# A change to a kernel

A Trainium2 kernel in raw Bass. Each change is traced through the code before it is run; then its result is given, and at the end why.

## The inputs

From the reference program:

~~~python
D_MODEL = 1024
BATCH = 1
SEQ = 256
DEPTH = 2
D_GROUP = D_MODEL // 4
HEAD_DIM = 64
N_GROUP_HEADS = D_GROUP // HEAD_DIM
RWKV_LORA_DECAY = 64
RWKV_LORA_AAA = 64
RWKV_LORA_GATE = 128
RWKV_LN_EPS = 64e-5
DILATED_PATTERNS = ((128, 1), (512, 4), (2048, 16))
MLA_Q_RANK = D_MODEL // 4
MLA_KV_RANK = D_MODEL // 8
MLA_NOPE_DIM = 64
MLA_ROPE_DIM = 32
MLA_V_DIM = D_GROUP // N_GROUP_HEADS
HGRN_CHUNK = 16
D_FF = 2816
N_EXPERTS = 8
TOP_K = 2
D_FF_EXPERT = 3584
ROPE_THETA = 10000.0
RMS_EPS = 1e-6
ATTN_BLOCK = 128
NEG_INF = -1e30
RWKV_COLS = (D_GROUP, D_GROUP, D_GROUP, RWKV_LORA_DECAY, RWKV_LORA_AAA, RWKV_LORA_GATE)
N_RWKV_COLS = sum(RWKV_COLS)
N_DIL_COLS = 3 * D_GROUP
MLA_COLS = (MLA_Q_RANK, MLA_KV_RANK, MLA_ROPE_DIM)
N_MLA_COLS = sum(MLA_COLS)
N_HGRN_COLS = 4 * D_GROUP
MIXER_COLS = (N_RWKV_COLS, N_DIL_COLS, N_MLA_COLS, N_HGRN_COLS)
N_IN_COLS = sum(MIXER_COLS)
N_DENSE_LAYERS = (DEPTH + 1) // 2
N_MOE_LAYERS = DEPTH // 2
~~~

The reference program's inputs, by name, type and shape:

~~~text
x: float32 [1, 256, 1024]
positions: int32 [1, 256]
mix_norm: float32 [2, 1024]
w_in: float32 [2, 1024, 3232]
w_out: float32 [2, 1024, 1024]
rwkv_mu: float32 [2, 1024]
rwkv_w0: float32 [2, 256]
rwkv_w2: float32 [2, 64, 256]
rwkv_a0: float32 [2, 256]
rwkv_a2: float32 [2, 64, 256]
rwkv_g2: float32 [2, 128, 256]
rwkv_k_k: float32 [2, 256]
rwkv_k_a: float32 [2, 256]
rwkv_r_k: float32 [2, 256]
rwkv_ln_w: float32 [2, 256]
rwkv_ln_b: float32 [2, 256]
mla_q_norm: float32 [2, 256]
mla_w_uq: float32 [2, 256, 384]
mla_kv_norm: float32 [2, 128]
mla_w_ukv: float32 [2, 128, 512]
hgrn_lb_logits: float32 [2, 256]
hgrn_g_norm: float32 [2, 256]
ffn_norm: float32 [2, 1024]
ffn_w1: float32 [1, 1024, 2816]
ffn_w3: float32 [1, 1024, 2816]
ffn_w2: float32 [1, 2816, 1024]
moe_router: float32 [1, 1024, 8]
moe_w1: float32 [1, 8, 1024, 3584]
moe_w3: float32 [1, 8, 1024, 3584]
moe_w2: float32 [1, 8, 3584, 1024]
final_norm: float32 [1024]
~~~

## The kernel

This version passes the check below. Parts that the changes do not touch are left out, as marked.

~~~python
from contextlib import ExitStack
import numpy as np
import concourse.bass as bass
from concourse import mybir
F32 = mybir.dt.float32
F32R = mybir.dt.float32r
I32 = mybir.dt.int32
U32 = mybir.dt.uint32
BF16 = mybir.dt.bfloat16
ALU = mybir.AluOpType
ACT = mybir.ActivationFunctionType
AX = mybir.AxisListType
P = 128
D = 1024
T = 256
DEPTH = 2
KT = D // P
TT = T // P
G = D // 4
GT = G // P
HD = 64
NH = G // HD
NM = NH * TT
UQ = 96
# ... lines 25 to 32 stand in the diff
NEG = -1e30
ROUND = 1.5 * 2.0 ** 23
TURN = (6.28125, 0.0019340515136718750, 1.2556659146e-06)
LEVELS = 7
# ... lines 37 to 43 left out
J_R, J_K, J_V, J_X, J_HQ, J_HF, J_HI, J_HG, J_DQ, J_DK, J_DV, J_CQ, J_CKV, J_KR = \
# ... lines 45 to 59 left out
NPAR = _at + KT
# ... lines 61 to 68 left out
def constants():
    c = np.zeros((P, NCONST), np.float32)
    def put(name, a):
        at, n = CCOL[name]
# ... lines 73 to 91 left out
        half = 1 << l
# ... lines 93 to 113 left out
def block_constants():
    i = np.arange(P)[:, None] % H
    q = np.arange(H)[None, :]
    parts = [i < q, i == q]
    for l in range(BLOCKS):
        half = 1 << l
        parts.append((i // (2 * half) == q // (2 * half)) & ((i // half) % 2 == 0) & ((q // half) % 2 == 1))
    return np.ascontiguousarray(np.concatenate(parts, 1).astype(np.float32))
def program(nc, A, out):
    ctx = ExitStack()
    with ctx:
        mixer = ExitStack()
        def sb(name, shape, dt=F32, where=ctx):
            return where.enter_context(nc.sbuf_tensor(name, shape, dt))
# ... lines 128 to 130 left out
        def sem(name):
            if name not in sems:
                sems[name] = ctx.enter_context(nc.semaphore(name))
            return sems[name]
        ring = sb("ring", [P, RING_M, KT, T])
        const = sb("const", [P, NCONST])
        par = sb("par", [P, NPAR])
# ... lines 138 to 146 left out
        xT = sb("xT", [P, KT, T])
# ... lines 148 to 151 left out
        wide = sb("wide", [P, KT, T])
        rstd = sb("rstd", [P, 2, T])
        xh = sb("xh", [P, KT, T], F32R)
# ... lines 155 to 160 stand in the diff
        kap, rha = (mx_sb(n, [P, GT, T]) for n in ("kap", "rha"))
        st = mx_sb("st", [P, GT, HD])
        fac = mx_sb("fac", [P, 2 * GT])
# ... lines 164 to 211 left out
        gh = sb("gh", [P, 2, T], F32R)
        gl = sb("gl", [P, 2, T], F32R)
        silu = sb("silu", [P, 2, T])
        gate = sb("gate", [P, 2, T])
        yj = sb("yj", [P, D])
        sel = sb("sel", [P, TT, C])
        hit = sb("hit", [P, 2, TT, C])
        fin = trig[:].rearrange("p a t -> p (a t)")
        rt = sb("rt", [P, T])
        jt = sb("jt", [P, 2 * MAXJOBS], I32)
# ... lines 222 to 227 stand in the diff
            return const[0:rows, at:at + n]
        def lvl(l):
            at = CCOL["lv"][0] + l * P
            return const[:, at:at + P]
        def later(ap, e):
            half = 1 << (e - 1)
            if len(ap.shape) == 2:
                return ap.rearrange("p (b h i) -> p b h i", h=2, i=half)[:, :, 1]
            return ap.rearrange("p a (b h i) -> p a b h i", h=2, i=half)[:, :, :, 1]
        def prm(name, layer, j, lo=0, hi=P):
            at, n = PCOL[name]
# ... lines 239 to 245 left out
        CH_D, CH_E = FF // P, FE // P
        PAIRS_D, PAIRS_E = CH_D // 2, CH_E // 2
        def last_unit(s):
            return max(u for u in range(LU) if u % RING_M == s)
        def own(eng, chain):
            count = {}
            def settle(ins, sig=chain):
                ins.then_inc(sem(sig), 1)
                count[sig] = count.get(sig, 0) + 1
                eng.wait_ge(sem(sig), count[sig])
# ... lines 256 to 268 left out
        class Run:
# ... lines 270 to 275 left out
            def up(self, m, part):
                if isinstance(m, int) and m == 0:
                    if self.follows and part == 0:
                        return self.stages - 1, 3
                    return self.stages + part, part
                return self.stages + 3 * m - 1 + part, (2, 0)[part]
# ... lines 282 to 290 left out
            def item(self, m):
                return self.items + self.parts * m
            def last_split(self, slot):
                return 1 + max(i for i in range(3 * self.pairs) if ORDER[i % SLOTS] == slot)
        dense = Run(PAIRS_D, False, 0, 0, 0, lambda s: before(1, s))
# ... lines 296 to 301 stand in the diff
            stage, buf = run.up(m, part)
            pe.wait_ge(sem("w_split"), stage + 1)
# ... lines 304 to 323 stand in the diff
            pe.wait_ge(sem("g_split"), run.before_pairs + m + 1)
            w = [b[:, buf].rearrange("p (a n) -> p a n", a=2) for b in (wh, wl)]
            for o in range(2 if run.moe else KT):
# ... lines 327 to 333 stand in the diff
                            ins = nc.tensor.matmul(bank[2 + o // 2][:, o % 2 * T:(o % 2 + 1) * T],
                                                   w[b][:, a, o * P:(o + 1) * P], g[:, a],
                                                   start=first and o % 2 == a == b == 0 and g is gh, stop=False,
                                                   skip_group_check=True)
                if last and not run.moe and o % 2 and o < KT - 1:
                    ins.then_inc(sem("acc_ready"), 1)
                if last and run.moe and not followed and o == 0:
                    ins.then_inc(sem("acc_ready"), 1)
            ins.then_inc(sem("stage_used"), 1)
# ... lines 343 to 348 stand in the diff
                pe_down(pe, run, m - 1, first=first)
            n = run.pairs - 1
            if run.moe:
# ... lines 352 to 365 left out
        def split_high(act, run, i, buf, used=None):
# ... lines 367 to 370 left out
            nc.scalar.activation(wh[:, buf], flat_slot(slot), ACT.Copy).then_inc(sem("w_high"), 1)
        def split_low(dve, run, i, buf, used=None):
# ... lines 373 to 375 left out
        def splitter(eng, fn, run):
            def up(m, part):
                early = run.follows and m == part == 0
                i = -1 if early else part if m == 0 else 3 * m - 1 + part
                fn(eng, run, i, run.up(m, part)[1], run.stages - 3 * run.pairs + 1 if early else None)
            def down(m, last=False, followed=False):
                i = 3 * run.pairs - 1 + followed if last else 3 * m + 4
                fn(eng, run, i, run.down(m, last, followed)[1], run.used() - 3 if followed else None)
# ... lines 384 to 393 stand in the diff
                    act.wait_ge(sem("scaled"), run.item(m) + item + 1)
                    nc.scalar.activation(silu[:, item], silu[:, item], ACT.Silu, bias=cst("zero")
                                         ).then_inc(sem("silu_done"), 1)
# ... lines 397 to 407 stand in the diff
        def act_start(act, run):
# ... lines 409 to 432 stand in the diff
            for item in range(run.parts):
                dve.wait_ge(sem("stage_used"), run.up(m, 1)[0] + 1)
                wait(dve, "g_split", run.before_pairs + m)
                b = up_bank(run, par, item)
                nc.vector.tensor_tensor(silu[:, item], b[:, 0:T], rstd[:, 1], ALU.mult)
                nc.vector.tensor_tensor(gate[:, item], b[:, T:2 * T], rstd[:, 1], ALU.mult).then_inc(sem("scaled"), 1)
        def dve_gate(dve, run, m, par):
            for item in range(run.parts):
                if not run.moe:
                    dve.wait_ge(sem("silu_done"), run.item(m) + item + 1)
                    nc.vector.tensor_tensor(gate[:, item], gate[:, item], silu[:, item], ALU.mult).then_inc(sem("gated"), 1)
# ... lines 444 to 454 stand in the diff
            if not run.moe:
# ... lines 456 to 483 stand in the diff
        def pe_ffn_dense(pe, norm):
            pe.wait_ge(sem("x_split"), x_before(0, 2) + 1)
# ... lines 486 to 491 left out
            pe_down(pe, dense, PAIRS_D - 1, True)
        def x_before(layer, i):
            return 2 * (3 * layer + i)
        def act_split_x(act, norm, halves=(0, 1)):
            for half in halves:
                hv = slice(4 * half, 4 * half + 4)
                if norm is not None:
                    act.wait_ge(sem("hT_ready"), norm * KT + 4 * half + 4)
                nc.scalar.activation(xh[:, hv], hT[:, hv], ACT.Copy).then_inc(sem("x_high"), 1)
# ... lines 501 to 505 left out
        def dve_split_x(dve, n, halves=(0, 1)):
            for half in halves:
                hv = slice(4 * half, 4 * half + 4)
# ... lines 509 to 511 left out
        def dve_ffn_dense(dve, tt_):
# ... lines 513 to 516 left out
            for u in range(NO):
                if u < NO - 1:
                    dve.wait_ge(sem("acc_ready"), u + 1)
                else:
                    dve.wait_ge(sem("stage_used"), 3 * PAIRS_D)
# ... lines 522 to 539 left out
        def pe_unit_half(pe, layer, u, part, o, lhs_is_weight):
            pe.wait_ge(sem("unit_split"), 2 * (layer * NU + u) + part + 1)
            groups = unit_columns(u) // P if lhs_is_weight else TT
            for c in range(groups):
                for k in range(4):
                    for n, (a, b) in enumerate(((0, 0), (0, 1), (1, 0))):
                        x, w = (xh, xl)[a][:, 4 * part + k], (mh, ml)[b][:, part, k]
                        l, r = (w[:, c * P:(c + 1) * P], x) if lhs_is_weight else (x[:, c * P:(c + 1) * P], w)
                        ins = nc.tensor.matmul(o[:, c * T:(c + 1) * T], l, r, start=part == c == k == n == 0,
# ... lines 549 to 572 left out
        def pe_out(o, q, i, k, c, start, stop):
            for n, (a, b) in enumerate(((0, 0), (0, 1), (1, 0))):
                ins = nc.tensor.matmul(o[:, c * T:(c + 1) * T], (oh, ol)[b][:, q % 2, i, c * P:(c + 1) * P],
                                       (xh, xl)[a][:, k], start=start and n == 0, stop=stop and n == 2,
                                       skip_group_check=True)
            return ins
        def pe_out_half(pe, layer, q):
            pe.wait_ge(sem("x_split"), x_before(layer, 1) + 1)
            pe.wait_ge(sem("out_split"), 2 * NO * layer + q + 1)
            for c in range(2):
                for i in range(4):
                    ins = pe_out(bank[2 + q], q, i, 4 * (i // 2) + 2 + i % 2, c, c == i == 0, False)
            ins.then_inc(sem("out_used"), 1)
        def pe_out_pair(pe, layer, q, last, beside=None):
            pe.wait_ge(sem("out_split"), 2 * NO * layer + q + 1)
            _, units = out_source(q)
            for at, u in sorted(enumerate(units), key=lambda x: x[1]):
                for c in range(2):
                    for i in range(2):
                        ins = pe_out(bank[2 + u], q, 2 * at + i, 4 * last + i, c, False, last and i == 1)
                if last or u % 2:
                    ins.then_inc(sem("out_used"), 1)
# ... lines 595 to 604 left out
        def R(name, i=0, n=None):
            at, w = rtc[name]
            return rt[:, at + i:at + (w if n is None else i + n)]
        def choice(name):
            return R(name).rearrange("p (t i) -> p i t", i=2)
        def jobs_of(eng):
            eng.wait_ge(sem("jobs_ready"), 1)
            return eng.value_load(jt[0:1, MAXJOBS:MAXJOBS + 1], min_val=1, max_val=MAXJOBS - 1)
        def last_job(eng):
# ... lines 614 to 627 stand in the diff
        def pe_moe(pe, mm, turn):
            pe.wait_ge(sem("small_in"), 64)
            for k in range(KT):
                pe.wait_ge(sem("hT_ready"), 2 * KT + k + 1)
                for tt in range(TT):
                    ins = nc.tensor.matmul(bank[6][:, tt * NE:(tt + 1) * NE], hT[:, k, tt * P:(tt + 1) * P], router[:, k],
                                           start=k == tt == 0, stop=k == KT - 1, skip_group_check=True)
            ins.then_inc(sem("logits_ready"), 1)
# ... lines 636 to 653 left out
            def gather_first():
                spin(4, 2)
                pe.wait_ge(sem("sel_built"), 1)
                for half in range(2):
                    for d in range(4):
                        for tt in range(TT):
                            k = 4 * half + d
                            mm(bank[5 + half][:, d * C:(d + 1) * C], hrows()[:, tt, k * P:(k + 1) * P], sel[:, tt],
                               tt == 0, tt == 1, "gathered" if d == 3 and tt else None)
            def gather(j):
                pe.wait_ge(sem("x_loaded"), 16 * j)
# ... lines 665 to 672 stand in the diff
            spin(4, 2)
            pe.wait_ge(sem("xm_copied"), 4)
            pe.wait_ge(sem("x_split"), x_before(1, 2) + 2)
            pe_up(pe, run, 0, 0, 0)
            pe_up(pe, run, 0, 0, 1)
            pe_steps(pe, run)
# ... lines 679 to 684 stand in the diff
                pe_up(pe, nxt, 0, 0, 0)
                pe.wait_ge(sem("x_split"), x_before(1, 2) + 2 * j + 2)
                pe_up(pe, nxt, 0, 0, 1)
# ... lines 688 to 696 stand in the diff
                for low in range(2):
                    for tt in range(TT):
                        nc.tensor.matmul(bank[LAST_BANKS[tt][half]][:], placed(tt), y_part(low, half), start=low == 0, stop=low == 1,
                                         skip_group_check=True).then_inc(sem("rows_scattered"), 1)
        def act_moe(act, copy, f):
            for b in range(4):
                act.wait_ge(sem("h_turned"), b + 1)
                copy(hrows()[:, :, b * T:(b + 1) * T], bank[b][:].rearrange("p (a t) -> p a t", a=TT), "h_copied")
            for b in range(4):
                act.wait_ge(sem("xm_turned"), b + 1)
                copy(xtok()[:, :, b * T:(b + 1) * T], bank[b][:].rearrange("p (a t) -> p a t", a=TT), "xm_copied")
            act.wait_ge(sem("gate_logit"), 1)
            f(R("e"), R("e"), ACT.Exp, "gate_exp")
            def gathered(j):
# ... lines 711 to 723 stand in the diff
            act_steps(act, job(0))
            n_jobs = jobs_of(act)
            with act.Fori(1, n_jobs) as j:
                run, nxt = job(j - 1), job(j, True)
                up, down = act_split(act, nxt)
                up(0, 0)
                act_end_a(act, run, True)
                act_gated_high(act, run, last)
                gathered(j)
# ... lines 733 to 735 left out
                act_start(act, nxt)
                act_steps(act, nxt)
            j = last_job(act)
            run = job(j)
# ... lines 740 to 746 stand in the diff
                    act.wait_ge(sem("acc_ready"), NO)
                else:
                    act.wait_ge(sem("stage_used"), run.used())
                nc.scalar.activation(y_part(0, half), acc_half(half), ACT.Copy
                                     ).then_inc(sem("last_high"), 1)
            for tt in range(TT):
                act.wait_ge(sem("rows_added"), tt + 1)
                f(hrows()[:, tt], xtok()[:, tt], ACT.Square, accum=ssq[:, tt:tt + 1])
                f(ssq[:, tt:tt + 1], ssq[:, tt:tt + 1], ACT.Sqrt, "std_ready", 1.0 / D, cst("eps_rms"))
        def dve_moe(dve, settle, tt_, ts, stt, recip):
# ... lines 757 to 784 left out
            ts(R("start"), R("start"), float(C), None, ALU.mult)
            def by_tile(name):
                return R(name).rearrange("p (t e) -> p t e", e=NE)
            tt_(by_tile("pos"), by_tile("pos"), R("start").unsqueeze(1).broadcast_to([P, TT, NE]), ALU.add)
            for i, oh in enumerate(("oh1", "oh2")):
                tt_(R("tmp"), R(oh), R("pos"), ALU.mult)
                settle(nc.vector.tensor_reduce(choice("slot")[:, i], by_tile("tmp"), AX.X, ALU.add))
            settle(nc.vector.tensor_copy(sidx[:], R("slot")), "slots_ready")
            def gathered(j):
# ... lines 794 to 804 stand in the diff
            iota16 = cst("iota")[:, 0:MAXJOBS]
            ts(R("job", 0, MAXJOBS), iota16, R("cum", 0, 1), None, ALU.is_ge)
            for e in range(1, NE):
                stt(R("job", 0, MAXJOBS), iota16, R("cum", e, 1), R("job", 0, MAXJOBS), ALU.is_ge, ALU.add)
            settle(nc.vector.tensor_copy(R("job", MAXJOBS, 1), R("cum", NE - 1, 1)))
            ts(R("job", MAXJOBS + 1, 1), R("cum", NE - 1, 1), -1.0, None, ALU.add)
            settle(nc.vector.tensor_copy(jt[:, 0:MAXJOBS + 2], R("job")), "jobs_ready")
            gathered(0)
            dve_start(dve, job(0))
            ts(R("tmp", 0, 1), R("job", MAXJOBS + 1, 1), -float(C), None, ALU.mult)
# ... lines 815 to 821 stand in the diff
            tt_(R("tmp", 4, 4), R("tmp", 4, 4), R("gate"), ALU.mult)
            tt_(R("tmp", 8, TT), in_last[:, 0], in_last[:, 1], ALU.add)
            dve_steps(dve, job(0))
            n_jobs = jobs_of(dve)
# ... lines 826 to 831 stand in the diff
                dve_gated_low(dve, run, last)
                gathered(j)
                up(0, 1)
# ... lines 835 to 841 stand in the diff
            run = job(j)
            dve_end_a(dve, run)
            dve_gated_low(dve, run, last)
            for half in range(2):
# ... lines 846 to 853 stand in the diff
                    x = xtok()[:, tt, half * 512:(half + 1) * 512]
                    stt(x, bank[LAST_BANKS[tt][half]][:], R("tmp", 8 + tt, 1), x, ALU.mult, ALU.add,
                        "rows_added" if half else "dve_chain")
            for tt in range(TT):
                dve.wait_ge(sem("std_ready"), 2 * DEPTH + tt + 1)
# ... lines 859 to 865 stand in the diff
                for i in range(2):
                    pool.indirect_dma_start(job_x, bass.IndirectOffsetOnAxis(ap=sidx[:, 2 * tt + i:2 * tt + i + 1], axis=0),
# ... lines 868 to 898 stand in the diff
                sp.dma_start(dst, src).then_inc(sem(f"w_ready{slot}"), 16)
            def mixer_unit(layer, u):
# ... lines 901 to 957 left out
        def _(pool):
            settle = own(pool, "pool_chain")
            pool.dma_start(posi, A["positions"].broadcast_to([P, T])).then_inc(sem("pos_in"), 16)
            pool.wait_ge(sem("w_ready2"), 16)
            pool.dma_start(lora[0:HD], A["rwkv_w2"].rearrange("l r g -> r l g")).then_inc(sem("small_in"), 16)
            pool.dma_start(lora[HD:P], A["rwkv_a2"].rearrange("l r g -> r l g")).then_inc(sem("small_in"), 16)
            pool.dma_start(g2[:], A["rwkv_g2"].rearrange("l r g -> r l g")).then_inc(sem("small_in"), 16)
            pool.dma_start(router[:], A["moe_router"][0].rearrange("(k p) e -> p k e", p=P)
                           ).then_inc(sem("small_in"), 16)
# ... lines 967 to 973 left out
            for layer in range(DEPTH):
# ... lines 975 to 992 left out
                for l in range(LEVELS + 1):
# ... lines 994 to 1009 left out
                    nxt = hend[:, GT * T - 2 * nb:GT * T - nb]
                    e1 = ev[:, :, 0:1].broadcast_to([P, nb, half])
                    e2 = ev[:, :, 1:2].broadcast_to([P, nb, half])
# ... lines 1013 to 1015 left out
                    settle(nc.gpsimd.tensor_tensor(nxt, ev[:, :, 0], ev[:, :, 1], ALU.mult))
                    settle(nc.gpsimd.tensor_copy(kn[:, :, 1], ko[:, :, 1]), "hgrn_level")
                    ends = nxt
                if layer == 0:
# ... lines 1020 to 1026 stand in the diff
                    for half in range(2):
                        if l > 1:
                            pool.wait_ge(sem("mx_ready"), 12 * layer + 2 * (l - 2) + half + 1)
                        hv = slice(4 * half, 4 * half + 4)
                        settle(nc.gpsimd.tensor_tensor(mtd[:, hv], atd[:, hv], over(blocks[:, 2 + l], 4), ALU.mult),
# ... lines 1032 to 1034 left out
        def _(pe):
            def mm(o, l, r, start=True, stop=True, sig=None):
                ins = nc.tensor.matmul(o, l, r, start=start, stop=stop)
                if sig:
                    ins.then_inc(sem(sig), 1)
            def turn(o, i, rows=P, sig=None):
                ins = nc.tensor.transpose(o, i, cst("id")[0:rows, 0:rows])
                if sig:
                    ins.then_inc(sem(sig), 1)
# ... lines 1044 to 1062 left out
            def unit(layer, u, parts=(0, 1)):
# ... lines 1064 to 1071 left out
                for part in parts:
                    if u == 0:
                        pe.wait_ge(sem("x_split"), x_before(layer, 0) + part + 1)
                    ins = pe_unit_half(pe, layer, u, part, bank[b], not token_major)
                    if part == 0:
                        ins.then_inc(sem("half_used"), 1)
                if 1 not in parts:
                    return
                if u == NU - 1:
                    for k in range(KT):
                        ins = nc.tensor.matmul(bank[b][HD:UQ, T:2 * T], unit_weights(u)[:, k, P:cols], hT[:, k],
                                               start=k == 0, stop=k == KT - 1)
                ins.then_inc(sem("unit_used"), 1)
            def head_sums(b, src, sig):
                for j in range(GT):
                    for c in range(TT):
                        at = 2 * (j * TT + c)
                        mm(bank[b][:, at:at + 2], src[:, j * T + c * P:j * T + (c + 1) * P], head_ends(),
                           sig=sig if j and c else None)
            def spread_heads(b, factors, sig):
                for j in range(GT):
                    for c in range(TT):
                        for i in range(2):
                            at = 2 * (j * TT + c) + i
# ... lines 1096 to 1103 left out
            for layer in range(DEPTH):
# ... lines 1105 to 1110 left out
                if layer == 0:
                    pe.wait_ge(sem("small_in"), 64)
# ... lines 1113 to 1252 left out
                SCORES, TURNED, ATTENDED = (4, 4, 4, 4, 0, 7, 0, 0), (5, 1), (1, 7)
# ... lines 1254 to 1284 left out
                def attend(n):
                    kind, h = n // NH, n % NH
# ... lines 1287 to 1290 left out
                    first, second = (bank[ATTENDED[kind]][:, c * G + h * HD:c * G + (h + 1) * HD] for c in range(TT))
# ... lines 1292 to 1297 left out
                def attend_out(kind):
                    pe.wait_ge(sem("ytok_ready"), nth(2, kind))
# ... lines 1300 to 1336 left out
                for l in range(1, LEVELS):
                    last = l == LEVELS - 1
# ... lines 1339 to 1368 left out
                def add(o, l, r, first=False, sig=None):
                    ins = nc.tensor.matmul(o, l, r, start=first, stop=False, skip_group_check=True)
                    if sig:
                        ins.then_inc(sem(sig), 1)
# ... lines 1373 to 1465 left out
        def _(act):
            settle = own(act, "act_chain")
            def f(o, i, func, sig="act_chain", scale=1.0, bias=None, accum=None):
                if bias is None and func != ACT.Copy:
                    bias = cst("zero", o.shape[0])
# ... lines 1471 to 1476 left out
            def copy(o, i, sig="act_chain"):
                settle(nc.scalar.copy(o, i), sig)
# ... lines 1479 to 1497 left out
            act.dma_start(par[:], A["par"]).then_inc(sem("par_in"), 16)
# ... lines 1499 to 1505 left out
            for layer in range(DEPTH):
# ... lines 1507 to 1602 left out
                def out_high(pair, src, sig):
                    nc.scalar.activation(xh[:, 2 * pair:2 * pair + 2], src, ACT.Copy).then_inc(sem(sig), 1)
                def ytok_high(kind):
                    act.wait_ge(sem("ytok_turned"), nth(2, kind))
# ... lines 1607 to 1662 left out
                if layer == 0:
                    for half in range(2):
# ... lines 1665 to 1667 left out
                        ins.then_inc(sem("x_high"), 1)
# ... lines 1669 to 1687 left out
        def _(dve):
# ... lines 1689 to 1729 left out
            for layer in range(DEPTH):
# ... lines 1731 to 1907 left out
                def normalise(kind):
                    dve.wait_ge(sem("attended"), nth(2 * NH, NH * kind + NH - 1))
# ... lines 1910 to 1914 left out
                def out_low(pair, src, high, n, sig=None):
# ... lines 1916 to 1918 left out
                    if sig:
                        ins.then_inc(sem(sig), 1)
# ... lines 1921 to 1960 left out
                def weighted_low(half):
# ... lines 1962 to 1965 left out
                    ins.then_inc(sem("x_split"), 1)
# ... lines 1967 to 1995 left out
    up = np.stack([w1.reshape(e, 2, 4, P, pairs, T), w3.reshape(e, 2, 4, P, pairs, T)], 5)
    up = up.transpose(0, 4, 1, 3, 2, 5, 6).reshape(e, pairs, 2, P, STAGE)
# ... lines 1998 to 2000 left out
        for part in range(2):
# ... lines 2002 to 2010 left out
        shape = inputs[f"{n}_w1"].shape[-2:]
# ... lines 2012 to 2029 left out
~~~

## The check

Each version is built for the chip and then run in the instruction-level simulator with its race detector on. The run must end, and the outputs must be finite and agree with the reference within bounds. A version can fail by a data race, a semaphore race, a deadlock, NaN or inf, wrong values, a read of memory that it has not written, or a refusal by the build. The simulator fills memory that was never written with NaN and refuses most reads of bytes that still belong to an earlier tile. The race detector takes semaphore waits and drains, with what follows from them, as order. Queue order serves between TensorE's matmuls and transposes, except in the row-tile case below; on another engine it does not order a compute instruction's write after an earlier compute instruction's read, whatever the distance. It also counts as data races, when nothing orders them, two engines on one PSUM bank and 32-partition quadrant, reads included; two matmuls from different row tiles of one tiling mode into one bank and quadrant; and two Pool instructions in which different Q7 cores both read or both write the same 16 partitions, the cores being counted from each operand's start partition. A wait on an engine's compute instruction covers its earlier compute instructions. Most reads of SBUF or PSUM bytes last written under another tensor's name are refused, padding included.

## Change 1, to the kernel above

~~~diff
--- before.py
+++ after.py
@@ -25,8 +25,9 @@
 FF = 2816
 FE = 3584
 NE = 8
-C = 96
+C = P
 MAXJOBS = 16
+GROW = 8
 RWKV_EPS = 64e-5
 RMS_EPS = 1e-6
 DECAY = float(np.exp(np.float32(-0.5)))
@@ -155,6 +156,7 @@
         xl = sb("xl", [P, KT, T], F32R)
         xrow = sb("xrow", [P, D])
         job_x, job_y = (nc.dram_tensor(n, (MAXJOBS * C, D), F32).ap() for n in ("job_x", "job_y"))
+        job_g = nc.dram_tensor("job_g", (MAXJOBS * C, GROW), F32).ap()
         proj = mx_sb("proj", [P, 26, T])
         diff = mx_sb("diff", [P, GT, T])
         rw = mx_sb("rw", [P, 10, GT, T])
@@ -222,6 +224,7 @@
         idx = sb("idx", [P, 16], U32)
         sidx = sb("sidx", [P, 2 * TT], U32)
         ssq = sb("ssq", [P, TT])
+        slot_gate = sb("slot_gate", [P, GROW])
         bank = [ctx.enter_context(nc.psum_tensor(f"bank{i}", [P, 512], F32)) for i in range(8)]
         def cst(name, rows=P):
             at, n = CCOL[name]
@@ -296,6 +299,7 @@
         def job(j, follows=False):
             return Run(PAIRS_E, True, 3 * PAIRS_D + 3 * PAIRS_E * j, 2 * PAIRS_D + PAIRS_E * j,
                        PAIRS_D + PAIRS_E * j, lambda s: before(3, s) + 3 * PAIRS_E // SLOTS * j, follows)
+        TURNS = 4
         def up_bank(run, par, item):
             return bank[par if run.moe else 6 * par + item]
         def pe_up(pe, run, m, par, part):
@@ -304,20 +308,27 @@
             if part == 0:
                 wait(pe, "gated", run.item(m - 1))
             w = [b[:, buf].rearrange("p (k n) -> p k n", n=2 * T) for b in (wh, wl)]
-            for item in range(2):
-                for kind in range(2):
-                    at = kind * T + item * P
-                    if run.moe:
-                        at_c = (2 * kind + item) * C
-                        o, first = up_bank(run, par, 0)[:, at_c:at_c + C], item == 0
-                    else:
-                        o, first = up_bank(run, par, item)[:, kind * T:(kind + 1) * T], True
+            for item in range(run.parts):
+                for kind in range(1 if run.moe else 2):
                     for k in range(4):
                         for n, (a, b) in enumerate(((0, 0), (0, 1), (1, 0))):
-                            x = (xh, xl)[a][:, 4 * part + k, 0:C if run.moe else T]
-                            ins = nc.tensor.matmul(o, w[b][:, k, at:at + P], x, start=first and part == kind == k == n == 0,
-                                                   stop=part == 1 and k == 3 and n == 2, skip_group_check=True)
+                            x = (xh, xl)[a][:, 4 * part + k]
+                            kw = {"start": part == kind == k == n == 0, "stop": part == 1 and k == 3 and n == 2,
+                                  "skip_group_check": True}
+                            if run.moe:
+                                ins = nc.tensor.matmul(up_bank(run, par, 0)[:], x[:, 0:C], w[b][:, k], **kw)
+                            else:
+                                at = kind * T + item * P
+                                ins = nc.tensor.matmul(up_bank(run, par, item)[:, kind * T:(kind + 1) * T],
+                                                       w[b][:, k, at:at + P], x, **kw)
             ins.then_inc(sem("stage_used"), 1)
+        def pe_turn_gated(pe, run, m):
+            if run.moe:
+                pe.wait_ge(sem("gated"), run.item(m) + 1)
+                pe.wait_ge(sem("g_split"), run.before_pairs + m)
+                for a in range(2):
+                    ins = nc.tensor.transpose(bank[TURNS][:, a * P:(a + 1) * P], gate[:, 0, a * P:(a + 1) * P], cst("id"))
+                ins.then_inc(sem("g_turned"), 1)
         def pe_down(pe, run, m, last=False, first=False, followed=False):
             stage, buf = run.down(m, last, followed)
             pe.wait_ge(sem("w_split"), stage + 1)
@@ -327,7 +338,7 @@
                 for a in range(2):
                     for g, b in ((gh, 0), (gh, 1), (gl, 0)):
                         if run.moe:
-                            ins = nc.tensor.matmul(bank[2 + o][0:C], g[:, a, 0:C], w[b][:, a, o * 512:(o + 1) * 512],
+                            ins = nc.tensor.matmul(bank[2 + o][:], g[:, a, 0:C], w[b][:, a, o * 512:(o + 1) * 512],
                                                    start=first and a == 0 and g is gh and b == 0, stop=False,
                                                    skip_group_check=True)
                         else:
@@ -343,6 +354,7 @@
         def pe_steps(pe, run, j=0):
             def step(m, par, first=False):
                 pe_up(pe, run, m, par, 0)
+                pe_turn_gated(pe, run, m - 1)
                 pe_up(pe, run, m, par, 1)
                 if first and run.moe:
                     wait(pe, "acc_copied", 2 * j)
@@ -384,10 +396,6 @@
             return up, down
         def act_split(act, run):
             return splitter(act, split_high, run)
-        def gated(buf, at=0):
-            if len(buf.shape) == 3:
-                return buf[:, :, 0:C]
-            return buf[:, at:at + 2 * C].rearrange("p (a c) -> p a c", c=C)
         def act_silu(act, run, m, par):
             for item in range(run.parts):
                 if not run.moe:
@@ -397,11 +405,15 @@
                     continue
                 act.wait_ge(sem("stage_used"), run.up(m, 1)[0] + 1)
                 wait(act, "gated", run.item(m - 1) + item + 1)
-                nc.scalar.activation(gated(silu), gated(up_bank(run, par, 0)), ACT.Silu, bias=cst("zero")
+                nc.scalar.activation(silu[:, item], up_bank(run, par, item)[:, 0:T], ACT.Silu, bias=cst("zero")
                                      ).then_inc(sem("silu_done"), 1)
         def act_gated_high(act, run, m):
-            act.wait_ge(sem("gated"), run.item(m) + run.parts)
-            o, i = (gated(gh), gated(gate)) if run.moe else (gh[:], gate[:])
+            if run.moe:
+                act.wait_ge(sem("g_turned"), run.before_pairs - PAIRS_D + m + 1)
+                o, i = gh[:, :, 0:C], bank[TURNS][:, 0:2 * C].rearrange("p (a c) -> p a c", c=C)
+            else:
+                act.wait_ge(sem("gated"), run.item(m) + 2)
+                o, i = gh[:], gate[:]
             prev = run.stages if isinstance(m, int) and m == 0 else run.down(m - 1)[0] + 1
             wait(act, "stage_used", prev)
             nc.scalar.activation(o, i, ACT.Copy).then_inc(sem("g_high"), 1)
@@ -409,24 +421,18 @@
             up, down = act_split(act, run)
             up(1, 1)
             act_silu(act, run, 0, 0)
-            if run.moe:
-                act_gated_high(act, run, 0)
             down(0)
         def act_steps(act, run):
             up, down = act_split(act, run)
             for m in range(1, run.pairs - 1):
-                if not run.moe:
-                    act_gated_high(act, run, m - 1)
+                act_gated_high(act, run, m - 1)
                 up(m + 1, 0)
                 act_silu(act, run, m, m % 2)
                 up(m + 1, 1)
-                if run.moe:
-                    act_gated_high(act, run, m)
                 down(m)
         def act_end_a(act, run, followed=False):
             m, par = run.pairs - 1, (run.pairs - 1) % 2
-            if not run.moe:
-                act_gated_high(act, run, m - 1)
+            act_gated_high(act, run, m - 1)
             act_split(act, run)[1](m, True, followed)
             act_silu(act, run, m, par)
         def dve_scale(dve, run, m, par):
@@ -444,11 +450,14 @@
                     continue
                 dve.wait_ge(sem("silu_done"), run.item(m) + item + 1)
                 wait(dve, "g_split", run.before_pairs + m)
-                nc.vector.tensor_tensor(gated(gate), gated(up_bank(run, par, 0), 2 * C), gated(silu), ALU.mult
+                nc.vector.tensor_tensor(gate[:, item], up_bank(run, par, item)[:, T:2 * T], silu[:, item], ALU.mult
                                         ).then_inc(sem("gated"), 1)
         def dve_gated_low(dve, run, m):
             dve.wait_ge(sem("g_high"), run.before_pairs + m + 1)
-            o, i, h = (gated(gl), gated(gate), gated(gh)) if run.moe else (gl[:], gate[:], gh[:])
+            if run.moe:
+                o, i, h = gl[:, :, 0:C], bank[TURNS][:, 0:2 * C].rearrange("p (a c) -> p a c", c=C), gh[:, :, 0:C]
+            else:
+                o, i, h = gl[:], gate[:], gh[:]
             nc.vector.tensor_tensor(o, i, h.bitcast(F32), ALU.subtract).then_inc(sem("g_split"), 1)
         def dve_start(dve, run):
             up, down = splitter(dve, split_low, run)
@@ -456,28 +465,23 @@
                 dve_scale(dve, run, 0, 0)
             up(1, 1)
             dve_gate(dve, run, 0, 0)
-            if run.moe:
-                dve_gated_low(dve, run, 0)
             down(0)
         def dve_steps(dve, run):
             up, down = splitter(dve, split_low, run)
             for m in range(1, run.pairs - 1):
-                if run.moe:
-                    up(m + 1, 0)
-                    dve_gate(dve, run, m, m % 2)
-                    up(m + 1, 1)
-                    dve_gated_low(dve, run, m)
-                else:
-                    dve_gated_low(dve, run, m - 1)
-                    up(m + 1, 0)
+                dve_gated_low(dve, run, m - 1)
+                up(m + 1, 0)
+                if not run.moe:
                     dve_scale(dve, run, m, m % 2)
                     up(m + 1, 1)
-                    dve_gate(dve, run, m, m % 2)
+                dve_gate(dve, run, m, m % 2)
+                if run.moe:
+                    up(m + 1, 1)
                 down(m)
         def dve_end_a(dve, run, followed=False):
             m, par = run.pairs - 1, (run.pairs - 1) % 2
+            dve_gated_low(dve, run, m - 1)
             if not run.moe:
-                dve_gated_low(dve, run, m - 1)
                 dve_scale(dve, run, m, par)
             splitter(dve, split_low, run)[1](m, True, followed)
             dve_gate(dve, run, m, par)
@@ -614,14 +618,12 @@
             return eng.value_load(jt[0:1, MAXJOBS + 1:MAXJOBS + 2], min_val=0, max_val=MAXJOBS - 2)
         def xtok():
             return hT[:].rearrange("p (a b) t -> p a (b t)", a=TT)
-        def yrow(tt, i):
-            return (xT, wide)[tt][:].rearrange("p (a b) t -> p a (b t)", a=2)[:, i]
         def placed(tt=slice(0, TT)):
-            return gh[0:C, tt, P:2 * P]
+            return gh[:, tt, C:2 * C]
         def y_part(low, half):
-            return (xh, xl)[low][0:C, 4 * half:4 * half + 4, P:2 * P]
+            return (xh, xl)[low][:, 4 * half:4 * half + 4, C:2 * C]
         def acc_half(half):
-            return bank[2 + half][0:C].rearrange("p (k c) -> p k c", c=P)
+            return bank[2 + half][:].rearrange("p (k c) -> p k c", c=C)
         LAST_BANKS = ((5, 6), (0, 1))
         def hrows():
             return wide[:].rearrange("p (a b) t -> p a (b t)", a=TT)
@@ -665,8 +667,8 @@
                 for half in range(2):
                     for d in range(4):
                         k = 4 * half + d
-                        turn(bank[5 + half][:, d * C:(d + 1) * C], xrow[0:C, k * P:(k + 1) * P], C,
-                             "gathered" if d == 3 else None)
+                        turn(bank[5 + half][:, d * C:(d + 1) * C], xrow[:, k * P:(k + 1) * P],
+                             sig="gathered" if d == 3 else None)
             last = PAIRS_E - 1
             gather_first()
             run = job(0)
@@ -679,6 +681,7 @@
             n_jobs = jobs_of(pe)
             with pe.Fori(1, n_jobs) as j:
                 run, nxt = job(j - 1), job(j, True)
+                pe_turn_gated(pe, run, last)
                 gather(j)
                 pe_down(pe, run, last, True, followed=True)
                 pe.wait_ge(sem("x_split"), x_before(1, 2) + 2 * j + 1)
@@ -688,9 +691,10 @@
                 pe_steps(pe, nxt, j)
             j = last_job(pe)
             run = job(j)
+            pe_turn_gated(pe, run, last)
             pe.wait_ge(sem("sel_built"), 2)
             for tt in range(TT):
-                turn(bank[7][0:C, tt * P:(tt + 1) * P], sel[:, tt], sig="place_turned" if tt else None)
+                turn(bank[7][:, tt * P:(tt + 1) * P], sel[:, tt], sig="place_turned" if tt else None)
             pe_down(pe, run, last, True)
             for half in range(2):
                 pe.wait_ge(sem("last_low"), half + 1)
@@ -711,13 +715,15 @@
                 for half in range(2):
                     act.wait_ge(sem("gathered"), 2 * j + half + 1)
                     nc.scalar.activation(xh[:, 4 * half:4 * half + 4, 0:C],
-                                         bank[5 + half][:, 0:4 * C].rearrange("p (k c) -> p k c", c=C), ACT.Copy
+                                         bank[5 + half][:].rearrange("p (k c) -> p k c", c=C), ACT.Copy
                                          ).then_inc(sem("x_high"), 1)
             def acc(j):
                 act.wait_ge(sem("stage_used"), job(j).used())
                 act.wait_ge(sem("y_stored"), 16 * j + 16)
+                act.wait_ge(sem("gate_loaded"), 16 * j + 16)
                 for half in range(2):
-                    nc.scalar.copy(yj[0:C, half * 512:(half + 1) * 512], bank[2 + half][0:C]).then_inc(sem("acc_copied"), 1)
+                    nc.scalar.activation(yj[:, half * 512:(half + 1) * 512], bank[2 + half][:], ACT.Copy,
+                                         scale=slot_gate[:, 0:1]).then_inc(sem("acc_copied"), 1)
             last = PAIRS_E - 1
             gathered(0)
             act_start(act, job(0))
@@ -740,7 +746,7 @@
             act_end_a(act, run)
             act_gated_high(act, run, last)
             act.wait_ge(sem("place_turned"), 1)
-            nc.scalar.activation(placed(), bank[7][0:C, 0:T].rearrange("p (a c) -> p a c", c=P), ACT.Copy).then_inc(sem("last_high"), 1)
+            nc.scalar.activation(placed(), bank[7][:, 0:T].rearrange("p (a c) -> p a c", c=C), ACT.Copy).then_inc(sem("last_high"), 1)
             f(tiny[:], cst("zero"), ACT.Sqrt)
             for half in range(2):
                 if half == 0:
@@ -794,11 +800,11 @@
                 for half in range(2):
                     dve.wait_ge(sem("x_high"), x_before(1, 2) + 2 * j + half + 1)
                     hv = slice(4 * half, 4 * half + 4)
-                    nc.vector.tensor_tensor(xl[:, hv, 0:C], bank[5 + half][:, 0:4 * C].rearrange("p (k c) -> p k c", c=C),
+                    nc.vector.tensor_tensor(xl[:, hv, 0:C], bank[5 + half][:].rearrange("p (k c) -> p k c", c=C),
                                             xh[:, hv, 0:C].bitcast(F32), ALU.subtract).then_inc(sem("x_split"), 1)
             last = PAIRS_E - 1
             for i in range(2):
-                settle(nc.vector.tensor_tensor(hit[:, i], cst("iota")[:, 0:C].unsqueeze(1).broadcast_to([P, TT, C]),
+                settle(nc.vector.tensor_tensor(hit[:, i], cst("iota").unsqueeze(1).broadcast_to([P, TT, C]),
                                                choice("slot")[:, i].unsqueeze(2).broadcast_to([P, TT, C]), ALU.is_equal))
             settle(nc.vector.tensor_tensor(sel[:], hit[:, 0], hit[:, 1], ALU.add), "sel_built")
             gates()
@@ -815,7 +821,7 @@
             ts(R("tmp", 4, 4), R("slot"), R("tmp", 0, 1), None, ALU.add)
             in_last = R("tmp", 4, 4).rearrange("p (t i) -> p i t", i=2)
             for i in range(2):
-                settle(nc.vector.tensor_tensor(hit[:, i], cst("iota")[:, 0:C].unsqueeze(1).broadcast_to([P, TT, C]),
+                settle(nc.vector.tensor_tensor(hit[:, i], cst("iota").unsqueeze(1).broadcast_to([P, TT, C]),
                                                in_last[:, i].unsqueeze(2).broadcast_to([P, TT, C]), ALU.is_equal))
             settle(nc.vector.tensor_tensor(sel[:], hit[:, 0], hit[:, 1], ALU.add), "sel_built")
             ts(R("tmp", 4, 4), R("tmp", 4, 4), 0.0, None, ALU.is_ge)
@@ -826,6 +832,7 @@
             with dve.Fori(1, n_jobs) as j:
                 run, nxt = job(j - 1), job(j, True)
                 up, down = splitter(dve, split_low, nxt)
+                dve_gated_low(dve, run, last - 1)
                 up(0, 0)
                 dve_gate(dve, run, last, last % 2)
                 splitter(dve, split_low, run)[1](last, True, True)
@@ -835,7 +842,6 @@
                 up(1, 0)
                 up(1, 1)
                 dve_gate(dve, nxt, 0, 0)
-                dve_gated_low(dve, nxt, 0)
                 down(0)
                 dve_steps(dve, nxt)
             j = last_job(dve)
@@ -846,8 +852,8 @@
                 dve.wait_ge(sem("last_high"), half + 2)
                 nc.vector.tensor_tensor(y_part(1, half), acc_half(half), y_part(0, half).bitcast(F32), ALU.subtract
                                         ).then_inc(sem("last_low"), 1)
-            dve.wait_ge(sem("fin_in"), 16)
-            dve.wait_ge(sem("rows_summed"), 2 * TT)
+            dve.wait_ge(sem("small_in"), 80)
+            dve.wait_ge(sem("y_rows"), 32 * TT)
             for tt in range(TT):
                 for half in range(2):
                     dve.wait_ge(sem("rows_scattered"), 3 + 4 * half + tt)
@@ -859,7 +865,7 @@
                 recip(ssq[:, tt:tt + 1], ssq[:, tt:tt + 1])
                 stt(hrows()[:, tt], xtok()[:, tt], ssq[:, tt:tt + 1], fin, ALU.mult, ALU.mult, "out_ready")
         def pool_moe(pool, settle):
-            pool.wait_ge(sem("zero_filled"), 16)
+            pool.wait_ge(sem("zero_filled"), 32)
             pool.wait_ge(sem("h_copied"), 4)
             pool.wait_ge(sem("slots_ready"), 1)
             for tt in range(TT):
@@ -868,31 +874,36 @@
                                             hrows()[:, tt], None).then_inc(sem("rows_placed"), 16)
             pool.wait_ge(sem("rows_placed"), 32 * TT)
             def load(j):
-                pool.dma_start(xrow[0:C], job_x[bass.ds(j * C, C), :]).then_inc(sem("x_loaded"), 16)
+                pool.dma_start(xrow[:], job_x[bass.ds(j * C, C), :]).then_inc(sem("x_loaded"), 16)
             def store(j):
                 pool.wait_ge(sem("acc_copied"), 2 * j + 2)
-                pool.dma_start(job_y[bass.ds(j * C, C), :], yj[0:C]).then_inc(sem("y_stored"), 16)
+                pool.dma_start(job_y[bass.ds(j * C, C), :], yj[:]).then_inc(sem("y_stored"), 16)
             pool.dma_start(fin, A["final_norm"].rearrange("(a d) -> a d", a=1).broadcast_to([P, D])
-                           ).then_inc(sem("fin_in"), 16)
+                           ).then_inc(sem("small_in"), 16)
+            def load_gates(j):
+                pool.dma_start(slot_gate[:], job_g[bass.ds(j * C, C), :]).then_inc(sem("gate_loaded"), 16)
             n_jobs = jobs_of(pool)
+            for tt in range(TT):
+                for i in range(2):
+                    pool.indirect_dma_start(job_g, bass.IndirectOffsetOnAxis(ap=sidx[:, 2 * tt + i:2 * tt + i + 1], axis=0),
+                                            R("gate", 2 * tt + i, GROW), None).then_inc(sem("rows_placed"), 16)
+            pool.wait_ge(sem("rows_placed"), 64 * TT)
+            load_gates(0)
             with pool.Fori(1, n_jobs) as j:
                 pool.wait_ge(sem("gathered"), 2 * j)
                 load(j)
                 store(j - 1)
+                load_gates(j)
             j = last_job(pool)
             pool.wait_ge(sem("y_stored"), 16 * j + 16)
             settle(nc.gpsimd.tensor_tensor(ssq[:], R("gate", 0, TT), R("gate", 0, TT), ALU.mult))
-            for tt in range(TT):
-                for i in range(2):
-                    pool.indirect_dma_start(yrow(tt, i), None, job_y,
-                                            bass.IndirectOffsetOnAxis(ap=sidx[:, 2 * tt + i:2 * tt + i + 1], axis=0)
-                                            ).then_inc(sem("y_rows"), 16)
-            pool.wait_ge(sem("y_rows"), 32 * TT)
-            for tt in range(TT):
-                for i in range(2):
-                    y = yrow(tt, i)
-                    settle(nc.gpsimd.tensor_scalar(y, y, choice("gate")[:, i, tt:tt + 1], None, ALU.mult))
-                    settle(nc.gpsimd.tensor_tensor(xtok()[:, tt], xtok()[:, tt], y, ALU.add), "rows_summed")
+            pool.wait_ge(sem("xm_copied"), 4)
+            for i in range(2):
+                for tt in range(TT):
+                    pool.indirect_dma_start(xtok()[:, tt], None, job_y,
+                                            bass.IndirectOffsetOnAxis(ap=sidx[:, 2 * tt + i:2 * tt + i + 1], axis=0),
+                                            compute_op=ALU.add).then_inc(sem("y_rows"), 16)
+                pool.wait_ge(sem("y_rows"), 16 * TT * (i + 1))
         @block.sync
         def _(sp):
             def load(slot, dst, src):
@@ -1020,7 +1031,9 @@
                     settle(nc.gpsimd.memset(xrow[:], 0.0))
                     for rows_, sig in ((job_x, "zero_filled"), (job_y, "y_stored")):
                         pool.dma_start(rows_.rearrange("(j p) d -> p j d", p=C),
-                                       xrow[0:C].unsqueeze(1).broadcast_to([C, MAXJOBS, D])).then_inc(sem(sig), 16)
+                                       xrow[:].unsqueeze(1).broadcast_to([P, MAXJOBS, D])).then_inc(sem(sig), 16)
+                    pool.dma_start(job_g.rearrange("(j p) d -> p j d", p=C),
+                                   xrow[:, 0:GROW].unsqueeze(1).broadcast_to([P, MAXJOBS, GROW])).then_inc(sem("zero_filled"), 16)
                 settle(nc.gpsimd.memset(xft[H:P, :, 0:H], 0.0))
                 pool.wait_ge(sem("chunk_masked"), 4 * layer + 1)
                 for l in range(1, BLOCKS):
~~~

### Trace

1. Hunks in order.
- Constants: `C` 96 to 128, `GROW = 8`; new DRAM `job_g` [2048, 8] and SBUF `slot_gate` [128, 8].
- `pe_up`: expert matmuls swap operands, so tokens sit on partitions and 512 features fill bank 0 or 1.
- `pe_turn_gated`: two transposes of `gate[:, 0]` into bank 4, semaphore `g_turned`.
- `pe_down`, `placed`, `y_part`, `acc_half`, gathers: 128 rows.
- ACT and DVE: `gated_high`/`gated_low` read bank 4 and move one step later for experts.
- `acc`: scales by `slot_gate[:, 0:1]`, waits `gate_loaded`.
- Pool: gate scatter, `load_gates`, accumulating gathers into `xtok()`; `fin_in` becomes `small_in`; `rows_summed` goes; `zero_filled` reaches 32.

2. Shapes in `pe_up`. `x[:, 0:C]` is [128, 128] and `w[b][:, k]` is [128, 512]; the output is [128 tokens, 512], one fp32 bank. Columns 0:256 are w1 and 256:512 are w3, by the `np.stack([...], 5)` and the `(k n)` view with n = 2T. `start` is true only at part = k = n = 0, so one clear precedes 24 accumulations. `run.parts` must be 1 for experts: the old single SiLU per pair ran in `range(run.parts)` over both halves, so it is 1. `silu[:, 0]` and `gate[:, 0]` are [128, 256]. Closed.

3. Bank 4. Does a transpose collide with a reader? For pair m, PE waits `g_split >= before_pairs + m`, which is DVE's low part of m-1. ACT reads after `g_turned`, DVE after `g_high`; the three engines take turns. The Trainium skill's PSUM page makes any two engines on one bank and quadrant an error, so this chain matters, and it is complete. Dense accumulators use banks 2 to 5, but their readers feed the hidden state that precedes `gated` here. Expert accumulators are banks 2 and 3, gathers 5 and 6, placement 7.

4. `g_turned` count. ACT waits `before_pairs - PAIRS_D + m + 1`: job 0, m = 0 gives 1; m = 13 gives 14; job 1, m = 0 gives 15. PE signals once per pair: m-1 in steps 1 to 13, then `last` in the loop or tail. Counts agree.

5. Reuse of `gate`. DVE writes pair m after `wait(dve, "g_split", run.before_pairs + m)`. The chain transpose, `g_high`, `g_split` lies behind that wait, so the PE read is covered. `silu` is rewritten after `gated`. `gh` waits `stage_used` for the previous down: for m = 0 of the next job that is `nxt.stages`, reached when the old job's last down ends.

6. Does the reordering deadlock? Middle step m = 5: PE does up(5,0), turn(4), up(5,1), down(4). DVE made gate(4) in its step 4. ACT gated_high(4) follows turn(4), DVE low(4) follows, then down(4) can run. ACT's up(6,0) needs up(5,0), already issued; down(5) needs down(4) used. No cycle. At the job border, DVE does low(12), up(0,0), gate(13), down(13), low(13); ACT does up(0,0), high(12), down(13), silu(13), high(13). DVE's low(12) waits on ACT, whose up(0,0) needs only stage 1 of the old job and a loaded slot. PE's turn(13) precedes `gather(j)`, and ACT's high(13) precedes `gathered(j)`. Then PE's down(13) has both inputs. The tail repeats this order. Closed.

7. Gate rows. `zero_filled` 32 covers the fills of `job_x` and `job_g`. `rows_placed` reaches 64 for x, then 128 = 64*TT for gates, waited before `load_gates(0)`. Indices 2*tt+i match `sidx` and the `(t i)` order of `choice`. In the loop `acc(j-1)` needs `gate_loaded` 16j; `load_gates(j)` follows `store(j-1)`, which waits `acc_copied` 2j, so ACT has finished reading. `y_stored` 16j+16 is one fill plus j stores. The last job's rows in `job_y` stay zero and are added by the placement matmul scaled by `tmp 8`.

8. Does the scatter read beyond the gates? `R("gate", 2*tt+i, GROW)` covers at+i to at+i+8. The gate block is 4 wide, so up to 7 neighbouring columns of `rt` travel along. Columns 1 to 7 of `slot_gate` are never used. If a neighbour is `tmp`, DVE writes it after `jobs_ready` and races; if unwritten, the read is of NaN bytes. The column table `rtc` is left out, so this stays open.

9. Accumulating gathers. Pool issues them, which the Trainium skill's DMA page requires for accumulate. It also warns that an accumulate beside another access of the same bytes loses writes: here both `tt` go to different halves of `hT`, then `y_rows` 32 is waited before i = 1, and 64 before DVE reads. `xm_copied` 4 orders ACT's writes first. The removed `rows_summed` wait is replaced by `y_rows` 64; the `ssq` write is settled before the DMAs, so it is covered as well.

10. `small_in`. Four early loads give 64; `fin` is issued after `slots_ready`, which follows PE's logits and hence both printed waits for 64. DVE waits 80. No wait can be met by the wrong increment.

11. Small things. The gather fills 4*128 = 512 columns of a bank. `y_part` takes columns 128:256 of `xh` and `xl`, apart from the token columns. Bare `cst("iota")` needs width 128; the constant table is left out. SBUF growth is 256 + 512 + 32 bytes a partition. A [P, 1] scale is legal on ScalarE.

12. Forecast: every traced chain closes. The riskiest new access is bank 4, closed by `pe.wait_ge(sem("g_split"), run.before_pairs + m)`. The residual risk is the 8-wide gate read over unprinted columns, as a race or an unwritten read. A pass is expected.

Verdict before the run: it passes the check (chance of passing: 69 in 100).

### Result

The version passed the check. It also gave the right result on a Trainium2 chip.

## Why change 1 passed

A near version produced NaN or inf:

~~~text
NonfiniteError: job_g has 488 nan elements, 47.65625%
~~~

From that version to this one:

~~~diff
--- before.py
+++ after.py
@@ -866,5 +866,5 @@
                 stt(hrows()[:, tt], xtok()[:, tt], ssq[:, tt:tt + 1], fin, ALU.mult, ALU.mult, "out_ready")
         def pool_moe(pool, settle):
-            pool.wait_ge(sem("zero_filled"), 16)
+            pool.wait_ge(sem("zero_filled"), 32)
             pool.wait_ge(sem("h_copied"), 4)
             pool.wait_ge(sem("slots_ready"), 1)
@@ -897,4 +897,5 @@
             j = last_job(pool)
             pool.wait_ge(sem("y_stored"), 16 * j + 16)
+            settle(nc.gpsimd.tensor_tensor(ssq[:], R("gate", 0, TT), R("gate", 0, TT), ALU.mult))
             pool.wait_ge(sem("xm_copied"), 4)
             for i in range(2):
@@ -1032,4 +1033,6 @@
                         pool.dma_start(rows_.rearrange("(j p) d -> p j d", p=C),
                                        xrow[:].unsqueeze(1).broadcast_to([P, MAXJOBS, D])).then_inc(sem(sig), 16)
+                    pool.dma_start(job_g.rearrange("(j p) d -> p j d", p=C),
+                                   xrow[:, 0:GROW].unsqueeze(1).broadcast_to([P, MAXJOBS, GROW])).then_inc(sem("zero_filled"), 16)
                 settle(nc.gpsimd.memset(xft[H:P, :, 0:H], 0.0))
                 pool.wait_ge(sem("chunk_masked"), 4 * layer + 1)
~~~

The weakest place is the new DRAM table `job_g`. The four indirect scatters write only the rows named in `sidx`, one per chosen token and expert, yet `load_gates` copies all 128 rows of a job into `slot_gate`, and `acc` scales every row of `bank[2 + half]` by `slot_gate[:, 0:1]`. Slots without a token are written by nothing except the zero fill, `pool.dma_start(job_g.rearrange(...), xrow[:, 0:GROW]...)`. `pool.wait_ge(sem("zero_filled"), 32)` requires both the `job_x` and `job_g` fills before the scatters, so no late zero overwrites a gate.

The near version has no such fill and waits for only 16. Its message fits: 488 / 0.4765625 = 1024 elements, which is 128 rows of `GROW` = 8. 488 / 8 = 61 whole rows were unwritten and 67 written. The accessor is likely a `load_gates` read; the message does not name the job.

The deciding rule is the check's: memory never written holds NaN. `rows_placed` at `64 * TT` = 128 then orders the scatters before the first load.

No chip run of the near version is shown. By the printed code, empty slots are not in `sidx`, so their `job_y` rows are not gathered.

The trace in hindsight. Step 7 decided it: it cites `zero_filled` 32 as covering both fills and `rows_placed` 128 before `load_gates(0)`. It did not say that only the fill writes the empty slots, which is what the near run exposes, and step 12 ranked bank 4 as riskier.

No step's conclusion is false here. Step 6's "The tail repeats this order" is loose on DVE: `dve_end_a` splits down(13) before gate(13), where the loop does gate(13) first; the order of turn(13), high(13), low(13) and PE's down(13) is the same.

Step 8 left open whether the 8-wide gate read strays over unwritten or racing columns of `rt`; the pass settles that for the simulated run. Step 11 left the width of `iota` open, and the pass settles it too. Both rested on left-out tables. Step 5's count for the previous down and step 6's order at the job border lean partly on left-out index lines.

To carry over. When a scatter fills a new DRAM table that is later loaded in whole blocks, count the rows the scatter can leave unwritten and find the fill, and its wait, that covers them before the first load.
